# A change to a kernel

A Trainium2 kernel in raw Bass. Each change is traced through the code before it is run; then its result is given, and at the end why.

## The inputs

From the reference program:

~~~python
D_MODEL = 1024
BATCH = 1
SEQ = 256
DEPTH = 2
GRID_W = 64
CTX_LEN = 256
EPS = 1e-6
N_HEADS = 8
Q_LORA = 384
KV_LORA = 256
QK_NOPE = 64
QK_ROPE = 32
V_HEAD = 64
ROPE_BASE = 10000.0
Q_BLOCK = 128
ATTN_SCALE = (QK_NOPE + QK_ROPE) ** -0.5
HY_WIDTH = 512
HY_EMB = 17
HY_FILTER_HIDDEN = 64
HY_DECAY_MIN = -math.log(1e-2) / 1.5
HY_DECAY_MAX = -math.log(1e-2) / 0.3
D_FF = 2816
N_EXPERTS = 8
TOP_K = 2
N_DENSE = (DEPTH + 1) // 2
N_MOE = DEPTH // 2
KV_START = Q_LORA
HY_START = KV_START + KV_LORA + QK_ROPE
GATE_START = HY_START + 3 * HY_WIDTH
IN_COLS = GATE_START + 2 * D_MODEL
DEPTH_2 = 1
CHUNK = 64
LEFT_CHUNKS = 8
BAND = (LEFT_CHUNKS + 1) * CHUNK
ATT_HEADS = 8
ATT_HEAD_DIM = 64
ATT_WIDTH = ATT_HEADS * ATT_HEAD_DIM
MAX_REL = 128
LRU_WIDTH = D_MODEL
LRU_BLOCKS = 16
LRU_BLOCK = LRU_WIDTH // LRU_BLOCKS
CONV_WIDTH = 4
LRU_C = 8.0
N_SUB = 3
PROJ_SIZES = (ATT_WIDTH, ATT_WIDTH, ATT_WIDTH, LRU_WIDTH, LRU_WIDTH, D_MODEL, D_MODEL)
def setup_inputs(seed=0):
    out = dict(first_inputs(seed))
    for name, value in second_inputs(seed + 1).items():
        if name != "x":
            out[name + "_2"] = value
    return out
def setup_inputs(seed=0):
    import zlib
    import numpy as np
    out = dict(_drawn_inputs(seed))
    spreads = {}
    factors = {'ctx': 3.884,
     'norm1_g': 4.102,
     'norm2_g': 16.256,
     'q_norm_g': 8.0,
     'kv_norm_g': 8.0,
     'hy_short_b': 5.704,
     'hy_b1': 5.701,
     'hy_b2': 4.954,
     'hy_freq': 8.0,
     'hy_decay': 5.527,
     'final_g': 7.539,
     'norm_post_2': 8.615,
     'conv_b_2': 3.459,
     'lru_ba_2': 59.457,
     'lru_bx_2': 26.516}
    for name, (base, spread) in spreads.items():
        noise = np.random.default_rng([zlib.crc32(name.encode()), seed]).standard_normal(out[name].shape)
        drawn = base * np.exp(spread * noise) if base else spread * noise
        out[name] = __import__('jax').numpy.asarray(drawn.astype(out[name].dtype))
    for name, factor in factors.items():
        out[name] = (out[name] * factor).astype(out[name].dtype)
    return out
~~~

## The kernel

This version passes the check below. Parts that the changes do not touch are left out, as marked.

~~~python
import math
from contextlib import ExitStack
import numpy as np
import concourse.bass as bass
from concourse import mybir
ALU = mybir.AluOpType
ACT = mybir.ActivationFunctionType
AX = mybir.AxisListType
F32 = mybir.dt.float32
F32R = mybir.dt.float32r
U32 = mybir.dt.uint32
P = 128
D = 1024
S = 256
NC = D // P
# ... lines 16 to 19 left out
HY = 512
HYC = HY // P
EMB, FH = 17, 64
DFF = 2816
HALF = DFF // P // 2
NE = 8
KV_START = Q_LORA
HY_START = KV_START + KV_LORA + ROPE
GATE_START = HY_START + 3 * HY
# ... lines 29 to 36 left out
SPL = 3
NMODB = (2 * 6 + 9) * D // 512
# ... lines 39 to 44 stand in the diff
CAP = P
GB = DFF // 256
# ... lines 47 to 57 left out
    chunks, ends, step, rank, slot = {}, [], 0, {"A": 0, "D": 0}, 0
    last = {}
    for name, bank, owner in order:
# ... lines 61 to 80 left out
VEC = {}
# ... lines 82 to 90 left out
CST = {}
# ... lines 92 to 97 left out
class Plan:
# ... lines 99 to 110 left out
    def chunk(self, name, owner, tiles=0, mod=False):
        if mod:
            self.mod_end += [self.steps + j + 1 for j in range(NC // 2)]
            self.steps += NC // 2 - 1
        t0 = self.tiles
        t1 = t0 + tiles
        for t in range(t0, t1):
            if t % TPS == TPS - 1 and t != t1 - 1:
                self.steps += 1
                self.slot_end[t // TPS] = self.steps
        self.steps += 1
        if tiles and t1 % TPS == 0:
            self.slot_end[t1 // TPS - 1] = self.steps
        self.order += [("split", s) for s in range(-(-t0 // TPS), -(-t1 // TPS))]
        self.tiles = t1
        self.rank[owner] += 1
        self.name[name] = len(self.c)
        self.c.append(dict(name=name, owner=owner, t0=t0, t1=t1, end=self.steps, rank=self.rank[owner]))
        self.complete.append(t1 // TPS)
# ... lines 130 to 143 left out
    def passes(self):
# ... lines 145 to 159 left out
        for i in range(BANKS):
            self.c.append(dict(name=f"drained{i}", owner="D", t0=self.tiles, t1=self.tiles, end=self.steps,
# ... lines 162 to 164 left out
    def side(self):
        b = self.mods
        if b > NMODB:
            return
        self.order += [("mod", 4 * b + j) for j in range(4)] if b < NMODB else []
        if b:
            self.chunk(f"modT{b-1}", "D")
        if b < NMODB:
            self.chunk(f"mod{b}", "A", mod=True)
        self.mods = b + 1
# ... lines 175 to 179 left out
def make_plan():
    p = Plan()
    def attn(l, tiles):
# ... lines 183 to 192 left out
        if l != "B":
            names = ["S0"] + [x for i in range(n) for x in ([f"S{i+1}"] if i + 1 < n else []) + [f"PT{i}"]]
# ... lines 195 to 203 stand in the diff
        for i in range(KVC):
# ... lines 205 to 213 left out
            p.chunk(f"{L}.uv{i}", "A", 2 * 4 if i == 3 else 0)
# ... lines 215 to 227 stand in the diff
            p.side()
        for s in range(2 if l == 0 else 1):
# ... lines 230 to 233 left out
            for c in range(HYC):
                p.chunk(f"{L}.y{s}{c}", "D")
        for n in range(NC):
# ... lines 237 to 240 left out
            p.side()
# ... lines 242 to 290 left out
    p.load_at = {key: g for g, key in enumerate(p.order) if key[0] == "mod" or key[1] < p.moe["slot"]}
# ... lines 292 to 295 left out
def build(nc, io):
# ... lines 297 to 299 left out
    with ExitStack() as ctx:
        def sb(name, shape, dt=F32):
            return ctx.enter_context(nc.sbuf_tensor(name, shape, dt))
        def sem(name):
            return ctx.enter_context(nc.semaphore(name))
        raw = sb("raw", [P, RAW, SLOT])
# ... lines 306 to 312 stand in the diff
        rounded = nc.alloc_sbuf_tensor_at("rounded", [P, ARENA], F32R, offset=arena_at)
        vec = sb("vec", [P, NVEC])
        cst = sb("cst", [P, NCST])
        modT = sb("modT", [P, (12 + 12 + 18) * 4, 3])
# ... lines 317 to 323 stand in the diff
        per = M["per"]
        PC = M["chunks"]
        def view(at, n, width, dt=F32):
            v = (arena if dt is F32 else rounded)[:, at:at + n * width]
            return v.rearrange("p (n w) -> p n w", n=n)
        def C(name, a=0, b=None):
            at, w = CST[name]
            return cst[:, at + a:at + (w if b is None else b)]
        def Vv(name, a=0, b=None):
            at, w = VEC[name]
            return vec[:, at + a:at + (w if b is None else b)]
        ident, ones = C("ident"), C("ones")
# ... lines 336 to 357 left out
        hthi_ready = sem("hthi_ready")
# ... lines 359 to 364 stand in the diff
        Y_ready = sem("Y_ready")
# ... lines 366 to 385 left out
        NORMS = ["L0.n1", "L0.nkv", "L0.nq", "L0.n2", "L1.n1", "L1.nkv", "L1.nq", "L1.n2", "final",
                 "B.pre0", "B.post0", "B.pre1", "B.post1", "B.pre2", "B.post2"]
        NORM_CHUNKS = {n: KVC if "nkv" in n else QC if "nq" in n else NC for n in NORMS}
        def norm_at(label, n=0):
            return sum(NORM_CHUNKS[m] for m in NORMS[:NORMS.index(label)]) + n
# ... lines 391 to 393 left out
        def split_at(label, n=0):
# ... lines 395 to 400 stand in the diff
        def wait_free(eng, name):
            eng.wait_ge(free_of[plan[name]["owner"]], plan[name]["rank"])
        def bank(name):
            return ps[:, plan.name[name] % BANKS, :]
# ... lines 405 to 412 left out
        def pass_bank(name):
            return ps[:, PC[name]["bank"], :]
# ... lines 415 to 426 left out
        def _(sp):
            sp.dma_start(vec[:, :], io["vec"]).then_inc(consts_in, 16)
# ... lines 429 to 462 left out
            for s in range(s1 + turns * RAW, NSPLIT):
                sp.wait_ge(lo_ready, s - RAW + 1)
                sp.dma_start(raw[:, (NMOD + s) % RAW, :], io["wsplit"][s - gone]).then_inc(raw_in[(NMOD + s) % RAW], 16)
            sp.wait_ge(out_ready, 1)
            sp.dma_start(io["out"].rearrange("(c p) t -> p c t", p=P), xs[:, :, S:2 * S]).then_inc(out_done, 16)
            sp.wait_ge(out_done, 16)
        @block.tensor
        def _(pe):
            st = {"step": 0}
            def step(mm):
                mm.then_inc(pe_step, 1)
                st["step"] += 1
            def begin(name):
                c = plan.name[name]
                if c >= BANKS:
                    wait_free(pe, plan.c[c - BANKS]["name"])
            def lin(name, mov, T, norm=None):
                begin(name)
                c = plan[name]
                for i, t in enumerate(range(c["t0"], c["t1"])):
# ... lines 483 to 488 left out
                    if norm:
                        pe.wait_ge(nlo_ready, split_at(norm, i + 1))
# ... lines 491 to 525 left out
            def side():
                b = mods[0]
                if b > NMODB:
                    return
                if b:
                    mod_turn(b - 1)
                if b < NMODB:
                    mod_block(b)
                mods[0] += 1
            def attention(l, tiles, qk, vt, pT, pv_rows, bufs=2):
# ... lines 536 to 549 left out
                def out(i):
                    hp, qt, hh = items[i]
# ... lines 552 to 611 left out
            def experts(hrow):
# ... lines 613 to 616 left out
                hh, hl = view(7936, 2 * GB, P, F32R), view(10752, 2 * GB, P, F32R)
# ... lines 618 to 687 left out
                    pe.sem_inc(pe_step, per["step"])
                all_passes(pe, one, skip)
                st["step"] = M["step"] + PASSES * per["step"]
                pe.wait_ge(act_free, M["A"] + PASSES * per["A"])
# ... lines 692 to 699 stand in the diff
                qk_ = lambda k: (hH[:, k, q0:q0 + T], hL[:, k, q0:q0 + T])
                mean_square(f"{L}.n1", view(0, NC, 512), NC, 512)
                for i in range(KVC):
                    lin(f"{L}.kv{i}", allk, 512, f"{L}.n1" if i == 0 else None)
# ... lines 704 to 732 left out
                def qk(hp, qt, hh):
                    h = 2 * hp + hh
# ... lines 735 to 781 stand in the diff
                    pe.wait_ge(z_ready, l + 1)
                    for t in range(2):
                        begin(f"{L}.z{s}{t}")
                        for c in range(HYC):
                            mm = pe.transpose(bank(f"{L}.z{s}{t}")[:, c * P:(c + 1) * P],
# ... lines 787 to 789 left out
                    for f in range(4):
                        begin(f"{L}.Z{s}{f}")
                        for t in range(2):
                            mm = pe.matmul(bank(f"{L}.Z{s}{f}"), Fm[:, t, f * P:(f + 1) * P], zrow[:, t, :],
# ... lines 794 to 918 left out
                mean_square(f"B.post{j}", view(2048, NC, S), NC, S)
        def splitter(one):
            st = {"s": 0}
            def ahead(name):
                c = plan.name[name]
                done = plan.complete[c - 1] if c else 0
                cap = min(x for x in caps if x >= st["s"])
                for s in range(st["s"], min(cap, max(done + SPL, -(-plan.c[c]["t1"] // TPS)))):
                    one(s)
                    st["s"] = s + 1
# ... lines 929 to 936 left out
        def _(act):
            for name in ("cst",):
                act.dma_start(cst[:, :], io[name]).then_inc(consts_in, 16)
            act.dma_start(xs[:, :, 0:S], io["ctxT"].rearrange("(c p) t -> p c t", p=P)).then_inc(consts_in, 16)
            act.dma_start(xs[:, :, S:2 * S], io["xT"].rearrange("(c p) t -> p c t", p=P)).then_inc(consts_in, 16)
# ... lines 942 to 948 left out
            def evac(name, *ops):
                ahead(name)
                wait_chunk(act, name)
                for op in ops:
                    ins = op(bank(name))
                ins.then_inc(act_free, 1)
            def square(src, dst, n):
                act.activation(dst[:, n, :], src[:, n, :], ACT.Square).then_inc(sq_ready, 1)
            def root(label, rst):
                ahead(label)
                wait_free(act, label)
                act.activation(rst, rst, ACT.Sqrt).then_inc(std_ready, 1)
# ... lines 961 to 969 left out
            def attention(l, tiles, scale, oh):
# ... lines 971 to 976 left out
                def exps(i):
# ... lines 978 to 980 left out
                    if l == "B":
                        act.activation(pb[:, i % 4, 0:nk], pb[:, i % 4, 0:nk], ACT.Exp, bias=small[:, j:j + 1],
                                       accum_out=small[:, 2 + j:3 + j]).then_inc(exp_ready, 1)
# ... lines 984 to 986 left out
                    act.activation(pb[:, j, 0:nk], bank(f"{l}.S{i}")[:, 0:nk], ACT.Exp, bias=small[:, j:j + 1],
                                   scale=scale, accum_out=small[:, 2 + j:3 + j]).then_inc(act_free, 1)
                exps(0)
                for i in range(n + 1):
                    if i + 1 < n:
                        exps(i + 1)
                    if i < n:
# ... lines 994 to 997 left out
                        act.activation(pT[:, i % 2, 0:nk], bank(f"{l}.PT{i}")[:, 0:nk], ACT.Copy).then_inc(act_free, 1)
                    if i >= 1 and (i - 1) % 2 == 1:
# ... lines 1000 to 1002 left out
                        act.activation(oh[:, hp, qt * P:(qt + 1) * P], bank(o)[:, 0:P], ACT.Copy).then_inc(ohi_ready, 1)
# ... lines 1004 to 1053 left out
            def experts():
                xh = view(4864, NC, P, F32R)
                sg = view(6912, 2, 256)
                hh = view(7936, 2 * GB, P, F32R)
# ... lines 1058 to 1098 left out
                all_passes(act, one, skip)
                st["s"] = M["slot"] + PASSES * PSLOTS
# ... lines 1101 to 1107 stand in the diff
                b = mods[0]
                if b < NMODB:
                    if b >= 2:
                        wait_chunk(act, f"modT{b-2}")
                    if st["s"]:
                        ahead(f"mod{b}")
                    wait_chunk(act, f"mod{b}")
                    act.activation(modrow[:, b % 2, :], bank(f"mod{b}"), ACT.Copy).then_inc(act_free, 1)
# ... lines 1116 to 1131 stand in the diff
                ahead(f"{L}.kr")
                for i in range(QC):
# ... lines 1134 to 1137 left out
                root(f"{L}.nkv", arena[:, 6656:7168])
                root(f"{L}.nq", arena[:, 7168:7168 + T])
# ... lines 1140 to 1144 left out
                for i in range(4):
                    evac(f"{L}.uk{i}",
# ... lines 1147 to 1149 left out
                for i in range(4):
                    evac(f"{L}.uv{i}", lambda o: act.activation(view(8192, 4, 512)[:, i, :], o, ACT.Copy))
# ... lines 1152 to 1167 stand in the diff
                        wait_chunk(act, f"{L}.hy{c}{v}")
                    side()
                ahead(f"{L}.z00")
                for s in range(T // S):
                    u = (0 if l == 0 else 2) + s
                    act.wait_ge(o_ready, u + 1)
                    act.activation(view(0, HYC, T, F32R)[:, :, s * S:(s + 1) * S], view(9216, HYC, S), ACT.Copy)\
                       .then_inc(hyhi_ready, 1)
                for n in range(NC):
                    merge(L, n, T, view(8192, 2, T), view(9216, 2, T))
                    side()
# ... lines 1179 to 1192 left out
                if l == 1:
                    act.wait_ge(comb_ready, 1)
                    act.activation(small[:, 18:20], small[:, 16:18], ACT.Sigmoid)
                    act.activation(small[:, 20:22], small[:, 16:18], ACT.Sigmoid, scale=-1.0).then_inc(gates_ready, 1)
# ... lines 1197 to 1282 left out
        def _(dve):
# ... lines 1284 to 1288 left out
            def split_lo(s):
                dve.wait_ge(hi_ready, s + 1)
                dve.tensor_tensor(wlo[:, s % SPL, :], raw[:, load_no(s) % RAW, :], whi[:, s % SPL, :].bitcast(F32),
                                  ALU.subtract).then_inc(lo_ready, 1)
            ahead, st = splitter(split_lo)
            def evac(name, *ops):
                ahead(name)
                wait_chunk(dve, name)
                for i, op in enumerate(ops):
                    ins = op(bank(name))
                    if i < len(ops) - 1:
                        link(ins)
                ins.then_inc(dve_free, 1)
            def norm(label, dim, T, rst, n_of, src, gain, shift, h32, lo, hi, full=False):
                variance(label, dim, T, rst)
                normalise(label, T, rst, n_of, src, gain, shift, h32, lo, hi, full)
# ... lines 1305 to 1337 left out
            def rope(name, T, at, dst, head, rest):
# ... lines 1339 to 1347 left out
                dve.tensor_tensor(tb, o[96:128, 0:T], C("sin")[96:128, w], ALU.mult).then_inc(dve_free, 1)
                wait_free(dve, name)
                dve.tensor_tensor(dst[64:96, head, :], ta, tb, ALU.add).then_inc(rope_ready, 1)
                dve.wait_ge(rope_ready, at)
            def attention(l, tiles, scale, oh, ol):
# ... lines 1353 to 1359 left out
                def maxima(i):
                    hp, qt, hh = items[i]
# ... lines 1362 to 1376 left out
                def probs(i):
# ... lines 1378 to 1384 left out
                    dve.tensor_scalar(pb[:, b, 0:keys(i)], pb[:, b, 0:keys(i)], small[:, 6 + j:7 + j], None, ALU.mult)\
# ... lines 1386 to 1388 left out
                for i in range(n + 1):
# ... lines 1390 to 1393 left out
                    if i >= 1 and (i - 1) % 2 == 1:
# ... lines 1395 to 1397 left out
                        c = slice(qt * P, (qt + 1) * P)
# ... lines 1399 to 1405 stand in the diff
                big = 1.5 * 2 ** 23
                link(dve.tensor_scalar(k, x, 1 / (2 * math.pi), big, ALU.mult, ALU.add))
                link(dve.tensor_scalar(k, k, big, None, ALU.subtract))
                link(dve.scalar_tensor_tensor(out=x, in0=k, scalar=-6.28125, in1=x, op0=ALU.mult, op1=ALU.add))
                link(dve.scalar_tensor_tensor(out=x, in0=k, scalar=-(2 * math.pi - 6.28125), in1=x, op0=ALU.mult,
                                              op1=ALU.add))
                dve.tensor_scalar(x, x, 3.1415925, -3.1415925, ALU.min, ALU.max).then_inc(filt_d, 1)
            def merge(l, n, T, sga, sgh, mg, tmp, last):
                ahead(f"{l}.ga{n}")
                wait_free(dve, f"{l}.ga{n}")
                evac(f"{l}.ba{n}", lambda o: dve.tensor_tensor(mg[:, n, :], sga[:, n % 2, :], o[:, 0:T], ALU.mult))
                ahead(f"{l}.gh{n}")
                wait_free(dve, f"{l}.gh{n}")
                evac(f"{l}.bh{n}", lambda o: dve.tensor_tensor(tmp, sgh[:, n % 2, :], o[:, 0:T], ALU.mult))
# ... lines 1420 to 1425 left out
            def merged_low(k, hi, lo, mg):
                dve.wait_ge(mhi_ready, k)
                dve.tensor_tensor(lo, mg, hi.bitcast(F32), ALU.subtract).then_inc(mlo_ready, 1)
# ... lines 1429 to 1473 left out
            def route(hf):
# ... lines 1475 to 1496 left out
                dve.tensor_copy(small[:, 22:23], small[:, 21:22]).then_inc(comb_ready, 1)
# ... lines 1498 to 1505 left out
                w3 = wtab[:, 0:NE, :].rearrange("p e t -> p t e")
# ... lines 1507 to 1529 left out
            def experts():
                xh, xlo = view(4864, NC, P, F32R), view(5888, NC, P, F32R)
                sg, hid32 = view(6912, 2, 256), view(7424, 2, 256)
                hh, hl = view(7936, 2 * GB, P, F32R), view(10752, 2 * GB, P, F32R)
# ... lines 1534 to 1537 left out
                def one(q, expert):
                    def lo(s):
                        r = (M["slot"] + s) % SPL
                        dve.wait_ge(hi_ready, q * PSLOTS + (M["slot"] + s + 1))
                        dve.tensor_tensor(wlo[:, r, :], raw[:, (NMOD + M["slot"] + s) % RAW, :],
                                          whi[:, r, :].bitcast(F32), ALU.subtract).then_inc(lo_ready, 1)
                    def turned(b):
                        dve.wait_ge(hthi_ready, q * GB + (b + 1))
                        dve.tensor_tensor(hl[:, 2 * b:2 * b + 2, :], pass_bank(f"HT{b}")[:, 0:2 * P]
                                          .rearrange("p (j t) -> p j t", j=2), hh[:, 2 * b:2 * b + 2, :].bitcast(F32),
                                          ALU.subtract).then_inc(dve_free, 1)
# ... lines 1549 to 1556 left out
                    for i in range(2):
                        dve.wait_ge(xhi_ready, q * 2 + (i + 1))
                        dve.tensor_tensor(xlo[:, 4 * i:4 * i + 4, :],
                                          pass_bank(f"X{i}").rearrange("p (k t) -> p k t", k=4),
                                          xh[:, 4 * i:4 * i + 4, :].bitcast(F32), ALU.subtract).then_inc(dve_free, 1)
# ... lines 1562 to 1592 left out
            def side():
                b = mods[0] - 1
                if 0 <= b < NMODB:
                    if st["s"]:
                        ahead(f"modT{b}")
                    wait_chunk(dve, f"modT{b}")
                    o = bank(f"modT{b}").rearrange("p (q j r) -> p q r j", q=4, j=4)
                    dve.tensor_reduce(modT[:, 4 * b:4 * b + 4, :], o[:, :, 0:3, :], AX.X, ALU.add).then_inc(dve_free, 1)
                mods[0] += 1
            def add_bias(name, col, n, rs, at=0):
                wait_free(dve, f"modT{(col + n - 1) // 4}")
                for r in rs:
                    m = modT[:, col:col + n, r]
                    ins = dve.tensor_tensor(m, m, Vv(name, at, at + n), ALU.add)
# ... lines 1607 to 1610 left out
            def late_modulation():
# ... lines 1612 to 1616 left out
                for j in range(3):
                    scale_vector(7 + j, 96 + 24 * j + 8, 2, Vv("pre", 8 * j, 8 * j + 8))
# ... lines 1619 to 1626 stand in the diff
            dve.wait_ge(lam_exp, 1)
            link(dve.tensor_scalar(a, e, 2.0, None, ALU.add))
            link(dve.reciprocal(a, a))
            link(dve.tensor_tensor(a, a, e, ALU.mult))
            link(dve.tensor_tensor(s2, a, a, ALU.mult))
            link(dve.tensor_scalar(acc_, s2, 1 / 15, 1 / 13, ALU.mult, ALU.add))
            for c in (1 / 11, 1 / 9, 1 / 7, 1 / 5, 1 / 3, 1.0):
                link(dve.tensor_tensor(acc_, acc_, s2, ALU.mult))
                link(dve.tensor_scalar(acc_, acc_, c, None, ALU.add))
# ... lines 1636 to 1650 stand in the diff
                for i in range(KVC):
                    evac(f"{L}.kv{i}", lambda o: dve.tensor_copy(pkv[:, i, :], o))
# ... lines 1653 to 1656 left out
                    ins = dve.tensor_copy(kT[64:96, h, :], kT[64:96, 0, :])
                link(ins)
# ... lines 1659 to 1664 stand in the diff
                          lambda n: pkv[:, n, :], lambda n: view(11264, KVC, 512, F32R)[:, n, :],
# ... lines 1666 to 1672 left out
                    ahead(f"{L}.uv{i}")
                for h in range(NH):
# ... lines 1675 to 1700 stand in the diff
                    for v in range(3):
                        dst = x0[:, c, :] if v == 2 else U[:, v, :]
                        d3 = dst.rearrange("p (s t) -> p s t", t=S)
                        w = [Vv(f"sw{l}", 12 * j + 4 * v + c, 12 * j + 4 * v + c + 1) for j in range(3)]
                        bb = Vv(f"sb{l}", 4 * v + c, 4 * v + c + 1)
                        def o3(o):
                            return o[:, 0:T].rearrange("p (s t) -> p s t", t=S)
                        evac(f"{L}.hy{c}{v}",
# ... lines 1709 to 1713 left out
                        if v == 1:
                            wait_free(dve, f"{L}.hy{c}1")
                            ins = dve.tensor_tensor(zT[:, c, :], U[:, 0, :], U[:, 1, :], ALU.mult)
                            if c == HYC - 1:
# ... lines 1718 to 1720 left out
                    side()
                dve.wait_ge(z_ready, l + 1)
                wait_free(dve, f"{L}.hy{HYC-1}2")
                zrow, Z, Y, T1 = view(8192, 2, 512), view(14336, 4, 512), view(4096, 4, 512), view(9216, 2, 512)
                for s in range(T // S):
                    u = (0 if l == 0 else 2) + s
                    for t in range(2):
                        evac(f"{L}.z{s}{t}", lambda o: dve.tensor_copy(zrow[:, t, :], o))
# ... lines 1729 to 1734 stand in the diff
                    link(dve.tensor_tensor(Z[:, 0:2, :], Z[:, 2:4, :], KF[:, 0:2, :], ALU.mult))
                    for t in range(2):
                        dve.scalar_tensor_tensor(out=Y[:, t, :], in0=T1[:, t, :], scalar=C("negm", t, t + 1),
# ... lines 1738 to 1741 left out
                    o32, tmp = view(9216, HYC, S), view(14336, 2, S)
                    for c in range(HYC):
# ... lines 1744 to 1750 stand in the diff
                        if c == HYC - 1:
# ... lines 1752 to 1755 left out
                    dve.tensor_tensor(view(2048, HYC, T, F32R)[:, :, s * S:(s + 1) * S], o32,
                                      view(0, HYC, T, F32R)[:, :, s * S:(s + 1) * S].bitcast(F32), ALU.subtract)\
# ... lines 1758 to 1760 left out
                for n in range(NC):
                    merge(L, n, T, view(8192, 2, T), view(9216, 2, T), mg, arena[:, 14336:14336 + T], n == NC - 1)
                    side()
# ... lines 1764 to 1816 left out
            for j in range(3):
# ... lines 1818 to 1824 left out
                else:
# ... lines 1826 to 1843 left out
                    dve.tensor_copy(small[:, 91:92], small[:, 8:9]).then_inc(lru_d, 1)
# ... lines 1845 to 1872 left out
                    dve.tensor_tensor(view(7168, NC, S, F32R), aa, view(2048, NC, S, F32R).bitcast(F32),
                                      ALU.subtract).then_inc(lru_d, 1)
# ... lines 1875 to 1884 left out
                link(dve.reciprocal(rst, rst))
# ... lines 1886 to 1890 left out
            dve.tensor_copy(small[:, 92:93], small[:, 8:9]).then_inc(out_ready, 1)
        @block.gpsimd
        def _(pool):
            def hidden_low(name, T):
                L = plan.loops.get(name, dict(times=2, half=0))
                hid_h, hid_l = view(FF_AT, HALF, T, F32R).bitcast(F32), view(FF_AT + HALF * T, HALF, T, F32R)
                h32 = view(FF_AT + 2 * HALF * T + 2 * T, 2, T)
                with pool.Fori(0, L["times"]) as q:
                    for f in range(HALF):
# ... lines 1900 to 1914 stand in the diff
            pool.dma_start(arena[:, 14592:14848], io["rt"]).then_inc(rt_in, 16)
            hidden_low("B.ff0", S)
            wait_free(pool, f"B.ff0.1.d{NC-1}")
            pool.dma_start(arena[:, 9216:13312], io["bias"]).then_inc(blk_in, 16)
            pool.dma_start(arena[:, 13312:15360], io["lru"]).then_inc(blk_in, 16)
# ... lines 1920 to 1928 left out
def _constants():
    c = np.zeros((P, NCST), np.float32)
    def put(name, a, rows=slice(0, P)):
        at, w = CST[name]
# ... lines 1933 to 1940 left out
    F = np.concatenate([Fr, Fi], 1)
# ... lines 1942 to 1969 left out
    emb = np.concatenate([lin[:, None], np.cos(phase), -np.sin(phase)], -1).T
    return c, np.ascontiguousarray(emb, np.float32)
def _lay_out(i):
# ... lines 1973 to 2026 left out
    at = 0
# ... lines 2028 to 2034 left out
    def put(name, a, rows=P):
        at, w = VEC[name]
# ... lines 2037 to 2063 left out
    cst, emb = _constants()
# ... lines 2065 to 2081 left out
def kernel(**inputs):
# ... lines 2083 to 2086 left out
    io = {k[3:]: nc.dram_tensor(k, a.shape, F32, kind="ExternalInput").ap() for k, a in arrays.items()}
    io["out"] = nc.dram_tensor("out_xT", (D, S), F32, kind="ExternalOutput").ap()
# ... lines 2089 to 2091 left out
~~~

## The check

Each version is built for the chip and then run in the instruction-level simulator with its race detector on. The run must end, and the outputs must be finite and agree with the reference within bounds. A version can fail by a data race, a semaphore race, a deadlock, NaN or inf, wrong values, a read of memory that it has not written, or a refusal by the build. The simulator fills memory that was never written with NaN and refuses most reads of bytes that still belong to an earlier tile.

## Change 1, to the kernel above

~~~diff
--- before.py
+++ after.py
@@ -39,6 +39,11 @@
 NMOD = NMODB * NC // 2
 BANKS = 6
 FIRST_MOD = 4
+FILTER_STAGES = [[f"f{l}.a" for l in range(2)], [f"f{l}.b" for l in range(2)],
+                 [f"f{l}.h{t}" for l in range(2) for t in range(4)], [f"f{l}.sum" for l in range(2)],
+                 [f"f{l}.K{t}" for l in range(2) for t in range(4)]]
+FILTER_AT = (dict(w=14336, h=4096, E=6144), dict(w=8192, h=10240, E=12288))
+FILTER_NORM = (8, 96)
 HSLOTS = 3 * HALF
 HCHUNKS = 2 * HALF + NC
 HA, HD = HALF, HALF + NC
@@ -195,9 +200,10 @@
             first = p[f"{l}.S0"]["rank"]
             for k, x in enumerate(names):
                 p[f"{l}.{x}"]["rank"] = first + k
-    for b in range(FIRST_MOD):
+    for b in range(FIRST_MOD + 1):
         p.side()
-    p.side()
+        for name in FILTER_STAGES[b]:
+            p.chunk(name, "D")
     for l in range(2):
         L = f"L{l}"
         p.chunk(f"{L}.n1", "D")
@@ -215,13 +221,6 @@
         for h in range(NH):
             p.chunk(f"{L}.uq{h}", "D", QC)
         attn(L, 4 if l == 0 else 2)
-        p.chunk(f"f{l}.a", "D")
-        p.chunk(f"f{l}.b", "D")
-        for t in range(4):
-            p.chunk(f"f{l}.h{t}", "D")
-        p.chunk(f"f{l}.sum", "D")
-        for t in range(4):
-            p.chunk(f"f{l}.K{t}", "D")
         for c in range(HYC):
             for v in range(3):
                 p.chunk(f"{L}.hy{c}{v}", "D", NC)
@@ -306,7 +305,9 @@
         whi = sb("whi", [P, SPL, SLOT], F32R)
         wlo = sb("wlo", [P, SPL, SLOT], F32R)
         xs = sb("xs", [P, NC, 2 * S])
+        early_at = -(-nc.sbuf_base // 32) * 32
         hH = sb("hH", [P, NC, 2 * S], F32R)
+        early = nc.alloc_sbuf_tensor_at("early", [P, NC * 2 * S], F32, offset=early_at)
         hL = sb("hL", [P, NC, 2 * S], F32R)
         arena_at = -(-nc.sbuf_base // 32) * 32
         arena = sb("arena", [P, ARENA])
@@ -317,7 +318,7 @@
         dv = sb("dv", [P, 14, NC])
         modrow = sb("modrow", [P, 2, 512])
         passes_i = sb("passes_i", [1, 8], mybir.dt.int32)
-        small = sb("small", [P, 96])
+        small = sb("small", [P, 104])
         idx = sb("idx", [P, 8], U32)
         ps = ctx.enter_context(nc.psum_tensor("ps", [P, 8, 512], F32))
         M = plan.moe
@@ -359,6 +360,8 @@
         table_ready = sem("table_ready")
         rt_in = sem("rt_in")
         filt_in = sem("filt_in")
+        spec_out = sem("spec_out")
+        spec_in = sem("spec_in")
         filt_d = sem("filt_d")
         filt_a = sem("filt_a")
         z_ready = sem("z_ready")
@@ -395,6 +398,9 @@
             return sum(NORM_CHUNKS[m] for m in SPLIT[:SPLIT.index(label)]) + n
         ATTN = {"L0": 0, "L1": 32, "B": 48}
         LAYERS = ((0, 0, 2 * S), (1, S, S))
+        spectra = nc.dram_tensor("spectra", (2, P, 4 * HY), F32, kind="Internal").ap()
+        def filter_work(l, at, n):
+            return early[0:FH, at:at + n] if l else arena[0:FH, 16384 + at:16384 + at + n]
         block = ctx.enter_context(nc.Block())
         def wait_chunk(eng, name):
             eng.wait_ge(pe_step, plan[name]["end"])
@@ -692,8 +698,53 @@
                 pe.wait_ge(dve_free, M["D"] + PASSES * per["D"])
             pe.wait_ge(consts_in, 64)
             pe.wait_ge(cact_ready, 1)
+            def filters(stage):
+                for l in range(2):
+                    W = FILTER_AT[l]
+                    if stage == 0:
+                        pe.wait_ge(filt_in, 16 * 5 * 2)
+                        begin(f"f{l}.a")
+                        step(pe.matmul(bank(f"f{l}.a")[0:FH, 0:S], filter_work(l, 0, 64)[0:EMB],
+                                       filter_work(l, 128, 256)[0:EMB], start=True, stop=True))
+                    if stage == 1:
+                        begin(f"f{l}.b")
+                        pe.wait_ge(filt_a, 3 + l)
+                        step(pe.matmul(bank(f"f{l}.b")[0:FH, 0:S], filter_work(l, 64, 64), filter_work(l, 384, 256),
+                                       start=True, stop=True))
+                    if stage == 2:
+                        pe.wait_ge(filt_a, 5 + l)
+                        for t in range(4):
+                            begin(f"f{l}.h{t}")
+                            w3 = W["w"] + (t % 2) * 512
+                            step(pe.matmul(bank(f"f{l}.h{t}"), filter_work(l, 640 + (t // 2) * P, P),
+                                           arena[0:FH, w3:w3 + 512], start=True, stop=True))
+                    if stage == 3:
+                        begin(f"f{l}.sum")
+                        pe.wait_ge(filt_d, 7 + l)
+                        ab = view(W["w"], 4, 512)
+                        for c in range(HYC):
+                            for t in range(4):
+                                mm = pe.matmul(bank(f"f{l}.sum")[:, c:c + 1], ab[:, t, c * P:(c + 1) * P],
+                                               ones[:, 0:1], start=(t == 0), stop=(t == 3))
+                        step(mm)
+                    if stage == 4:
+                        pe.wait_ge(filt_d, 9 + l)
+                        Fm = C("F").rearrange("p (t f) -> p t f", t=2)
+                        hsum, hdif, h1 = view(W["w"], 2, 512), view(W["w"] + 1024, 2, 512), view(W["h"], 4, 512)
+                        for f in range(4):
+                            begin(f"f{l}.K{f}")
+                            o = bank(f"f{l}.K{f}")
+                            src = hsum if f < 2 else hdif
+                            for t in range(2):
+                                mm = pe.matmul(o, Fm[:, t, f * P:(f + 1) * P], src[:, t, :], start=(t == 0),
+                                               stop=(t == 1 and f != 2))
+                            if f == 2:
+                                for t in range(2):
+                                    mm = pe.matmul(o, C("alt2"), h1[:, 2 * t + 1, :], start=False, stop=(t == 1))
+                            step(mm)
             for b in range(FIRST_MOD + 1):
                 side()
+                filters(b)
             for l, q0, T in LAYERS:
                 L = f"L{l}"
                 allk = lambda k: (hH[:, k, :], hL[:, k, :])
@@ -735,47 +786,12 @@
                     nk = S if l == 0 and qt < 2 else 2 * S
                     return qT[0:QD, h, qt * P:(qt + 1) * P], kT[0:QD, h, 0:nk], nk
                 attention(L, T // P, qk, view(8192, 4, 512), view(15360, 2, 512), view(14336, 2, 512))
-                pe.wait_ge(filt_in, 16 * 5 * (l + 1))
-                fw = 16384
-                begin(f"f{l}.a")
-                step(pe.matmul(bank(f"f{l}.a")[0:FH, 0:S], arena[0:EMB, fw:fw + 64], arena[0:EMB, fw + 128:fw + 384],
-                               start=True, stop=True))
-                begin(f"f{l}.b")
-                pe.wait_ge(filt_a, 3 * l + 2)
-                step(pe.matmul(bank(f"f{l}.b")[0:FH, 0:S], arena[0:FH, fw + 64:fw + 128],
-                               arena[0:FH, fw + 384:fw + 640], start=True, stop=True))
-                pe.wait_ge(filt_a, 3 * l + 3)
-                for t in range(4):
-                    begin(f"f{l}.h{t}")
-                    step(pe.matmul(bank(f"f{l}.h{t}"), arena[0:FH, fw + 640 + (t // 2) * P:fw + 640 + (t // 2 + 1) * P],
-                                   arena[0:FH, 14336 + (t % 2) * 512:14336 + (t % 2 + 1) * 512], start=True, stop=True))
-                begin(f"f{l}.sum")
-                pe.wait_ge(filt_d, 5 * l + 4)
-                ab = view(14336, 4, 512)
-                for c in range(HYC):
-                    for t in range(4):
-                        mm = pe.matmul(bank(f"f{l}.sum")[:, c:c + 1], ab[:, t, c * P:(c + 1) * P], ones[:, 0:1],
-                                       start=(t == 0), stop=(t == 3))
-                step(mm)
-                pe.wait_ge(filt_d, 5 * l + 5)
-                Fm = C("F").rearrange("p (t f) -> p t f", t=2)
-                hsum, hdif, h1 = view(14336, 2, 512), view(15360, 2, 512), view(4096, 4, 512)
-                for f in range(4):
-                    begin(f"f{l}.K{f}")
-                    o = bank(f"f{l}.K{f}")
-                    src = hsum if f < 2 else hdif
-                    for t in range(2):
-                        mm = pe.matmul(o, Fm[:, t, f * P:(f + 1) * P], src[:, t, :], start=(t == 0),
-                                       stop=(t == 1 and f != 2))
-                    if f == 2:
-                        for t in range(2):
-                            mm = pe.matmul(o, C("alt2"), h1[:, 2 * t + 1, :], start=False, stop=(t == 1))
-                    step(mm)
                 for c in range(HYC):
                     for v in range(3):
                         lin(f"{L}.hy{c}{v}", qk_, T)
                     side()
                 zT, zrow, Z, Y = view(0, HYC, T), view(8192, 2, 512), view(14336, 4, 512), view(4096, 4, 512)
+                Fm = C("F").rearrange("p (t f) -> p t f", t=2)
                 G = C("G").rearrange("p (f t) -> p f t", f=4)
                 for s in range(T // S):
                     u = (0 if l == 0 else 2) + s
@@ -1101,7 +1117,7 @@
             act.wait_ge(consts_in, 64)
             act.activation(Vv("c3"), Vv("c3"), ACT.Silu).then_inc(cact_ready, 1)
             act.wait_ge(lam_abs, 1)
-            e_lam = arena[:, 8256:8264]
+            e_lam = small[:, 32:40]
             act.activation(e_lam, e_lam, ACT.Exp).then_inc(lam_exp, 1)
             mods = [0]
             def side():
@@ -1116,16 +1132,30 @@
                 mods[0] = b + 1
             for b in range(FIRST_MOD + 1):
                 side()
+                if b == 0:
+                    for l in range(2):
+                        act.wait_ge(filt_d, 1 + l)
+                        W = FILTER_AT[l]
+                        for t in range(2):
+                            ins = act.activation(view(W["E"], 2, 1024)[:, t, :], arena[:, W["w"] + 1024:W["w"] + 2048],
+                                                 ACT.Exp, scale=C("negt", t, t + 1))
+                        ins.then_inc(filt_a, 1)
+                if b < 2:
+                    for l in range(2):
+                        act.wait_ge(filt_d, 3 + 2 * b + l)
+                        r = filter_work(l, (384, 640)[b], S)
+                        act.activation(r, r, ACT.Sin).then_inc(filt_a, 1)
             for l, q0, T in LAYERS:
                 L = f"L{l}"
                 if l == 0:
                     for n in range(NC):
                         square(xs, view(0, NC, 512), n)
-                root(f"{L}.n1", arena[:, 4096:4608])
+                root(f"{L}.n1", early[:, 3584:4096] if l == 0 else arena[:, 4096:4608])
                 his(f"{L}.n1", NC, lambda n: view(0, NC, 512)[:, n, :], lambda n: hH[:, n, :],
                     lambda r, n: x_scale(L, 0, r, n)[1], 2)
                 for i in range(KVC):
                     ahead(f"{L}.kv{i}")
+                act.wait_ge(spec_out, 32)
                 for i in range(KVC):
                     wait_free(act, f"{L}.kv{i}")
                     square(view(15360, KVC, 512), view(4096, KVC, 512), i)
@@ -1152,16 +1182,6 @@
                 for h in range(NH):
                     ahead(f"{L}.uq{h}")
                 attention(L, T // P, SCALE, view(10240, 4, T, F32R))
-                ahead(f"f{l}.a")
-                act.wait_ge(filt_d, 5 * l + 1)
-                for t in range(2):
-                    ins = act.activation(view(8192, 2, 1024)[:, t, :], arena[:, 15360:16384], ACT.Exp,
-                                         scale=C("negt", t, t + 1))
-                ins.then_inc(filt_a, 1)
-                for i, at in enumerate((384, 640)):
-                    act.wait_ge(filt_d, 5 * l + 2 + i)
-                    r = arena[0:FH, 16384 + at:16384 + at + S]
-                    act.activation(r, r, ACT.Sin).then_inc(filt_a, 1)
                 for c in range(HYC):
                     for v in range(3):
                         ahead(f"{L}.hy{c}{v}")
@@ -1399,7 +1419,7 @@
                         dve.tensor_tensor(ol[:, hp, c], bank(o)[:, 0:P], oh[:, hp, c].bitcast(F32), ALU.subtract)\
                            .then_inc(dve_free, 1)
             def sine_argument(name, l, i, at, tmp):
-                x, k = arena[0:FH, 16384 + at:16384 + at + S], arena[0:FH, 16384 + tmp:16384 + tmp + S]
+                x, k = filter_work(l, at, S), filter_work(l, tmp, S)
                 evac(name, lambda o: dve.tensor_scalar(x, o[0:FH, 0:S], Vv(f"fb{i}{l}")[0:FH, :], Vv(f"freq{l}")[0:FH, :],
                                                        ALU.add, ALU.mult))
                 wait_free(dve, name)
@@ -1619,8 +1639,36 @@
                     link(dve.scalar_tensor_tensor(out=dv[:, 10 + j, :], in0=modT[:, 112 + 24 * j:120 + 24 * j, 2],
                                                   scalar=(0.5, 1.0, 0.5)[j], in1=Vv("post", 8 * j, 8 * j + 8),
                                                   op0=ALU.mult, op1=ALU.mult))
+            def filters(stage):
+                for l in range(2):
+                    W = FILTER_AT[l]
+                    h = view(W["h"], 4, 512)
+                    if stage == 0:
+                        sine_argument(f"f{l}.a", l, 1, 384, 640)
+                    if stage == 1:
+                        sine_argument(f"f{l}.b", l, 2, 640, 384)
+                    if stage == 2:
+                        dve.wait_ge(filt_a, 1 + l)
+                        E = view(W["E"], 4, 512)
+                        for t in range(4):
+                            evac(f"f{l}.h{t}", lambda o: dve.scalar_tensor_tensor(
+                                out=h[:, t, :], in0=o, scalar=C("h1m", t // 2, t // 2 + 1) if t % 2 else 1.0,
+                                in1=E[:, t, :], op0=ALU.mult, op1=ALU.mult))
+                        wait_free(dve, f"f{l}.h3")
+                        dve.scalar_tensor_tensor(out=view(W["w"], 4, 512), in0=h, scalar=-1.0, in1=h, op0=ALU.mult,
+                                                 op1=ALU.max).then_inc(filt_d, 1)
+                    if stage == 3:
+                        at = FILTER_NORM[l]
+                        evac(f"f{l}.sum", lambda o: dve.reciprocal(small[:, at:at + HYC], o[:, 0:HYC]))
+                        h4 = arena[:, W["h"]:W["h"] + 2048].rearrange("p (t w c) -> p t w c", t=2, w=2)
+                        dve.tensor_tensor(view(W["w"], 2, 512), h4[:, :, 0, :], h4[:, :, 1, :], ALU.add)
+                        dve.tensor_tensor(view(W["w"] + 1024, 2, 512), h4[:, :, 0, :], h4[:, :, 1, :], ALU.subtract)\
+                           .then_inc(filt_d, 1)
+                    if stage == 4:
+                        for f in range(4):
+                            evac(f"f{l}.K{f}", lambda o: dve.tensor_copy(view(W["E"], 4, 512)[:, f, :], o))
             dve.wait_ge(consts_in, 64)
-            a, e, s2, acc_ = (arena[:, 8192 + 64 * i:8200 + 64 * i] for i in range(4))
+            a, e, s2, acc_ = (small[:, 24 + 8 * i:32 + 8 * i] for i in range(4))
             dve.tensor_scalar(dv[:, 13, :], Vv("lam"), -1.0, 0.0, ALU.mult, ALU.max)
             link(dve.scalar_tensor_tensor(out=a, in0=Vv("lam"), scalar=-1.0, in1=Vv("lam"), op0=ALU.mult, op1=ALU.max))
             dve.tensor_scalar(e, a, -1.0, None, ALU.mult).then_inc(lam_abs, 1)
@@ -1636,15 +1684,21 @@
             link(dve.tensor_tensor(acc_, acc_, a, ALU.mult))
             link(dve.scalar_tensor_tensor(out=acc_, in0=acc_, scalar=2.0, in1=dv[:, 13, :], op0=ALU.mult, op1=ALU.add))
             link(dve.tensor_scalar(dv[:, 13, :], acc_, -8.0, None, ALU.mult))
+            dve.wait_ge(filt_in, 16 * 5 * 2)
+            for l in range(2):
+                dec = arena[:, FILTER_AT[l]["w"] + 1024:FILTER_AT[l]["w"] + 2048]
+                dve.scalar_tensor_tensor(out=dec, in0=dec, scalar=-1.0, in1=dec, op0=ALU.mult, op1=ALU.max)\
+                   .then_inc(filt_d, 1)
             for b in range(FIRST_MOD + 1):
                 side()
+                filters(b)
             add_bias("bm0", 0, 16, (0, 1))
             for r in range(2):
                 scale_vector(r, 8, r, Vv("n10"))
             for l, q0, T in LAYERS:
                 L = f"L{l}"
                 hf = view(0, NC, 512)
-                norm(f"{L}.n1", D, 512, arena[:, 4096:4608], NC, lambda n: xs[:, n, :],
+                norm(f"{L}.n1", D, 512, early[:, 3584:4096] if l == 0 else arena[:, 4096:4608], NC, lambda n: xs[:, n, :],
                      lambda r, n: x_scale(L, 0, r, n)[0], lambda r, n: x_scale(L, 0, r, n)[1],
                      lambda n: hf[:, n, :], lambda n: hL[:, n, :], lambda n: hH[:, n, :])
                 pkv, pq = view(15360, KVC, 512), view(8192, QC, T)
@@ -1659,6 +1713,7 @@
                 for i in range(QC):
                     evac(f"{L}.q{i}", lambda o: dve.tensor_copy(pq[:, i, :], o[:, 0:T]))
                 rkv, rq = arena[:, 6656:7168], arena[:, 7168:7168 + T]
+                dve.wait_ge(spec_out, 32)
                 variance(f"{L}.nkv", KV_LORA, 512, rkv)
                 variance(f"{L}.nq", Q_LORA, T, rq)
                 normalise(f"{L}.nkv", 512, rkv, KVC, lambda n: pkv[:, n, :], lambda r, n: Vv(f"kvn{l}", n, n + 1), None,
@@ -1675,26 +1730,7 @@
                     rope(f"{L}.uq{h}", T, for_l + 2 + h, qT, h, True)
                 oh, ol = view(10240, 4, T, F32R), view(12288, 4, T, F32R)
                 attention(L, T // P, SCALE, oh, ol)
-                dve.wait_ge(filt_in, 16 * 5 * (l + 1))
-                dec = arena[:, 15360:16384]
-                dve.scalar_tensor_tensor(out=dec, in0=dec, scalar=-1.0, in1=dec, op0=ALU.mult, op1=ALU.max).then_inc(filt_d, 1)
-                sine_argument(f"f{l}.a", l, 1, 384, 640)
-                sine_argument(f"f{l}.b", l, 2, 640, 384)
-                hh, E = view(4096, 4, 512), view(8192, 4, 512)
-                dve.wait_ge(filt_a, 3 * l + 1)
-                for t in range(4):
-                    evac(f"f{l}.h{t}", lambda o: dve.scalar_tensor_tensor(
-                        out=hh[:, t, :], in0=o, scalar=C("h1m", t // 2, t // 2 + 1) if t % 2 else 1.0, in1=E[:, t, :],
-                        op0=ALU.mult, op1=ALU.mult))
-                wait_free(dve, f"f{l}.h3")
-                dve.scalar_tensor_tensor(out=view(14336, 4, 512), in0=hh, scalar=-1.0, in1=hh, op0=ALU.mult, op1=ALU.max).then_inc(filt_d, 1)
-                evac(f"f{l}.sum", lambda o: dve.reciprocal(small[:, 8:12], o[:, 0:HYC]))
-                h4 = arena[:, 4096:6144].rearrange("p (t w c) -> p t w c", t=2, w=2)
-                dve.tensor_tensor(view(14336, 2, 512), h4[:, :, 0, :], h4[:, :, 1, :], ALU.add)
-                dve.tensor_tensor(view(15360, 2, 512), h4[:, :, 0, :], h4[:, :, 1, :], ALU.subtract).then_inc(filt_d, 1)
                 KF = view(6144, 4, 512)
-                for f in range(4):
-                    evac(f"f{l}.K{f}", lambda o: dve.tensor_copy(KF[:, f, :], o))
                 zT, x0 = view(0, HYC, T), view(2048, HYC, T)
                 U = view(16384, 2, T)
                 for c in range(HYC):
@@ -1729,6 +1765,7 @@
                     for f in range(4):
                         evac(f"{L}.Z{s}{f}", lambda o: dve.tensor_copy(Z[:, f, :], o))
                     wait_free(dve, f"{L}.Z{s}3")
+                    dve.wait_ge(spec_in, 16 * (l + 1))
                     dve.tensor_tensor(T1, Z[:, 2:4, :], KF[:, 2:4, :], ALU.mult)
                     dve.tensor_tensor(Y[:, 2:4, :], Z[:, 0:2, :], KF[:, 2:4, :], ALU.mult)
                     link(dve.tensor_tensor(Y[:, 0:2, :], Z[:, 0:2, :], KF[:, 0:2, :], ALU.mult))
@@ -1744,7 +1781,7 @@
                         zc, xc = zT[:, c, s * S:(s + 1) * S], x0[:, c, s * S:(s + 1) * S]
                         link(dve.tensor_scalar(tmp[:, 0, :], zc, Vv(f"hb{l}", c, c + 1), None, ALU.mult))
                         evac(f"{L}.y{s}{c}", lambda o: dve.scalar_tensor_tensor(
-                            out=tmp[:, 1, :], in0=o[:, 0:S], scalar=small[:, 8 + c:9 + c], in1=tmp[:, 0, :],
+                            out=tmp[:, 1, :], in0=o[:, 0:S], scalar=small[:, FILTER_NORM[l] + c:FILTER_NORM[l] + c + 1], in1=tmp[:, 0, :],
                             op0=ALU.mult, op1=ALU.add))
                         wait_free(dve, f"{L}.y{s}{c}")
                         ins = dve.tensor_tensor(o32[:, c, :], tmp[:, 1, :], xc, ALU.mult)
@@ -1900,15 +1937,22 @@
                         pool.wait_ge(hidhi_ready, q * HALF + (L["half"] * HALF + f + 1))
                         pool.tensor_tensor(hid_l[:, f, :], h32[:, f % 2, :], hid_h[:, f, :], ALU.subtract)\
                             .then_inc(hidlo_ready, 1)
+            for l in range(2):
+                pool.dma_start(filter_work(l, 0, 64)[0:EMB], io["fw1"][l]).then_inc(filt_in, 16)
+                pool.dma_start(filter_work(l, 64, 64), io["fw2"][l]).then_inc(filt_in, 16)
+                pool.dma_start(filter_work(l, 128, 256)[0:EMB], io["emb"]).then_inc(filt_in, 16)
+                w = FILTER_AT[l]["w"]
+                pool.dma_start(arena[0:FH, w:w + 1024], io["fw3"][l]).then_inc(filt_in, 16)
+                pool.dma_start(arena[:, w + 1024:w + 2048], io["decay"][l:l + 1, :].broadcast_to([P, 1024]))\
+                    .then_inc(filt_in, 16)
+            for l in range(2):
+                wait_free(pool, f"f{l}.K3")
+                E = FILTER_AT[l]["E"]
+                pool.dma_start(spectra[l], arena[:, E:E + 2048]).then_inc(spec_out, 16)
+            pool.wait_ge(spec_out, 32)
             for l, q0, T in LAYERS:
                 wait_free(pool, f"L{l}.O{len(attention_order('', T // P)) // 2 - 1}")
-                fw = 16384
-                pool.dma_start(arena[0:EMB, fw:fw + 64], io["fw1"][l]).then_inc(filt_in, 16)
-                pool.dma_start(arena[0:FH, fw + 64:fw + 128], io["fw2"][l]).then_inc(filt_in, 16)
-                pool.dma_start(arena[0:EMB, fw + 128:fw + 384], io["emb"]).then_inc(filt_in, 16)
-                pool.dma_start(arena[0:FH, 14336:15360], io["fw3"][l]).then_inc(filt_in, 16)
-                pool.dma_start(arena[:, 15360:16384], io["decay"][l:l + 1, :].broadcast_to([P, 1024]))\
-                    .then_inc(filt_in, 16)
+                pool.dma_start(arena[:, 6144:8192], spectra[l]).then_inc(spec_in, 16)
                 if l == 0:
                     hidden_low("L0.ff", T)
             wait_free(pool, f"L1.bh{NC-1}")
~~~

### Trace

**Step 1. Hunks in order.**
- FILTER_STAGES, FILTER_AT and FILTER_NORM are new constants.
- make_plan: the filter chunks `f{l}.*` move out of the layers into the five leading `side()` turns, one stage per turn.
- `early`: an F32 alias [P, 4096] at hH's offset.
- `small` goes from 96 to 104 columns.
- New semaphores `spec_out` and `spec_in`; new Internal DRAM tensor `spectra`; new helper `filter_work`.
- PE: `filters(stage)` after each leading side; the old filter block goes; `Fm` is re-made in the layer.
- ACT: e_lam moves to small[32:40]; exponentials and sines move to turns 0 and 1; the L0.n1 root goes to early[3584:4096]; there is a wait on spec_out 32. The old block, with its `ahead(f"{l}.a")` call, goes.
- DVE: `filters(stage)`, lambda temporaries in small, decay absolute values up front, waits on spec_out and spec_in, the new norm column, the old block gone.
- Pool: all ten filter loads come first, spectra are written out, and one reload is done per layer.

**Step 2. Arena ranges.** Do the two filters collide? Layer 0 has w 14336:16384, h 4096:6144, E 6144:8192 and work 16384:17280. Layer 1 has w 8192:10240, h 10240:12288, E 12288:14336 and work early[0:896]. These are disjoint. The L0.n1 squares use 0:4096, which none of them touches. The lambda temporaries left 8192 onward, where layer 1's w now lands; DVE's `small[:, 24 + 8 * i:32 + 8 * i]` with i=1 is 32:40, the same range ACT uses.

**Step 3. early against hH.** The range early[3584:4096] is hH[:, 7, :]. ACT's `his` writes hH[7] from hf[7], and hf[7] is made from the rst in that range. The wait inside `his` is in omitted lines. With n rising to 7, the last printed reader of rst is the norm that feeds hf[7], so nothing printed breaks it. Layer 1's work at early[0:896] is last read by the f1.h matmuls, whose banks DVE evacuates before it reaches the norm.

**Step 4. Counts.** filt_in: ten loads, 160, and both waiters ask for `16 * 5 * 2`, the full sum. filt_d: decay 1, 2; a 3, 4; b 5, 6; h 7, 8; sums 9, 10. ACT waits 1+l, then 3+2b+l, which gives 3, 4, 5, 6. PE waits 7+l and 9+l. filt_a: E 1, 2; first sine 3, 4; second sine 5, 6. PE waits 3+l and 5+l, and DVE waits 1+l. Every number agrees with its producer. spec_out is waited at 32, the full sum of its two transfers. spec_in is 16 and 32, and the second load is issued only after L1's last O, which DVE reaches after meeting 16. The DMA page of the Trainium skill says only the full count means the data has landed, and these waits take the full count.

**Step 5. Plan order against engines.** The plan gives mod0, f0.a, f1.a, modT0, mod1, f0.b, f1.b, and so on. PE issues `side()` then `filters(b)` with l outside t, which is the same. DVE evacuates in the same order, so the ranks match. Eight h chunks over six banks need frees from f0.h, which DVE gives in order.

**Step 6. What does the first DVE evacuation drag in?** `sine_argument` calls `evac(name, ...)`, and evac begins with `ahead(name)`, without a guard. Inside:
`done = plan.complete[c - 1] if c else 0`
`for s in range(st["s"], min(cap, max(done + SPL, -(-plan.c[c]["t1"] // TPS))))`.
For f0.a, c is 1. mod0 has no tiles, so complete[0] = 0 // TPS = 0 and done is 0. t1 is 0, and SPL is 3. The range is 0 to min(cap, 3), so `split_lo(0)` is issued at once. Its first line is `dve.wait_ge(hi_ready, s + 1)`, a wait for 1. DVE is a single instruction stream, so the f0.a evacuation sits behind that wait.

Could cap be 0? cap is the smallest caps entry not below st["s"]; an entry of 0 would hold st["s"] at 0 for good, and no split would ever be made. So cap is at least 1, and at least split 0 is attempted.

**Step 7. Who raises hi_ready to 1?** split_lo takes whi[s % SPL], the rounded high part, and waits hi_ready for it. ACT has its own `ahead(name)` in `evac` and `root`; the definition of its split is in omitted lines 942 to 948. ACT's stream from the start, as printed:
- Silu, then the lambda Exp.
- `side()` for b=0: the guard `if st["s"]: ahead(f"mod{b}")`. st["s"] is 0, so nothing is split; then mod0 is copied.
- `act.wait_ge(filt_d, 1 + l)` for 1 and 2: DVE's decay instructions come before any evac, so both pass, and E is made.
- `act.wait_ge(filt_d, 3 + 2 * b + l)` with b=0, l=0: a wait for 3.

filt_d 3 is the last instruction of sine_argument for f0.a on DVE, after the evac. So ACT waits for DVE's first sine argument, and DVE waits in split_lo(0) for ACT's first split.

The next ACT call to `ahead` that is not guarded by st["s"] is `root(f"{L}.n1", ...)`, after all five turns. The old filter block opened on ACT with `ahead(f"f{l}.a")`; its replacement in turn 0 has no such call.

**Step 8. Can the circle be broken elsewhere?** Might another engine make the high part? PE passes f0.a and f1.a, then in turn 1 reaches `pe.wait_ge(filt_a, 3)`, ACT's sine, and stops there too. Pool waits for f0.K3. SP loads and makes no high part. The guards `if st["s"]` on both ACT's and DVE's side turns show that splitting was meant to start only after these turns; before the change DVE first split at L0.n1, where ACT's root also calls `ahead` before its wait. An unprinted ACT split in 942 to 948 would have to advance st["s"] first, and nothing printed shows one.

A second brake exists: in p.order, mods 0 to 19 precede split 0. If RAW is below 20, its load also depends on PE consuming mods it can no longer reach. RAW's value is left out, so this is not counted.

**Step 9. Remaining places.** Norm columns: layer 0 holds small[8:12] across L0's attention, whose printed columns end at 6+j, with j presumably 0 or 1. Layer 1 holds 96:100, which is inside 104. E is written out only after K3 is freed, and later writers at 6656 and 12288 follow spec_out 32. The growth of 32 bytes is small. Operands keep the kinds of the removed block.

**Step 10. Weighing.** The sums, ranges and counts close. The circle of steps 6 and 7 is met at the first filter evacuation on every schedule: DVE needs hi_ready 1, ACT needs filt_d 3, and each stands before the instruction that would serve the other. The remaining doubt lies in the omitted lines of ACT's splitter and in caps. The forecast is that the run stops there, with no output written.

Verdict before the run: it deadlocks (chance of passing: 9 in 100).

### Result

The version deadlocked.

~~~text
DeadlockException: Deadlock detected!
simulate(): machine quiescent with 26 timeline(s) still parked — deadlock:
  core 0 I-1237: parked on SemWait { wait: SyncWait { sync_type: semaphore, id: 138, ant_name: Some("filt_a"), wait_mode: sem_ge_imm, wait_value: Some(3), wait_reg: None }, receive_overhead_ns: 29 }
  core 0 I-13353: parked on SemWait { wait: SyncWait { sync_type: semaphore, id: 137, ant_name: Some("filt_d"), wait_mode: sem_ge_imm, wait_value: Some(3), wait_reg: None }, receive_overhead_ns: 8 }
  core 0 I-16995: parked on SemWait { wait: SyncWait { sync_type: semaphore, id: 111, ant_name: Some("hi_ready"), wait_mode: sem_ge_imm, wait_value: Some(1), wait_reg: None }, receive_overhead_ns: 7 }
[cut]
~~~

## Trying a fix

Steps 6 and 7 found this fault. The parked waits match their circle: `hi_ready` 1 is DVE's `split_lo(0)` inside `evac`, `filt_d` 3 is ACT's first sine, and `filt_a` 3 is PE's stage 1. The message is cut after these. The repair must keep DVE's first split out of the filter turns.

~~~diff
--- before.py
+++ after.py
@@ -1313,5 +1313,6 @@
             ahead, st = splitter(split_lo)
             def evac(name, *ops):
-                ahead(name)
+                if st["s"] or name[:2] not in ("f0", "f1"):
+                    ahead(name)
                 wait_chunk(dve, name)
                 for i, op in enumerate(ops):
~~~

During the leading turns `st["s"]` is 0, so the evacuations of `f0` and `f1` chunks issue no split, as in both `side` functions, and `filt_d` can reach 3. The filter chunks carry no tiles, so splitting resumes at L0.n1 with unchanged counts. That start likely rests on an `ahead` in the left-out `variance`. The hidden risk is a race around `early`, the reused arena or `small`; the printed ranges and waits speak for a pass. Chance of passing: 72 in 100.

The patched version passed the check.

The run confirms that with no split before the filter evacuations the program ends, and that `early`, `small` and the reused arena show no race or wrong value in the simulator; the patched version was not run on a chip. The patch cures the fault and gives up nothing of the change: ACT split nothing in those turns either. The forecast's reliance on an `ahead` in the left-out `variance` stays a guess at its place.

## Why change 1 failed

An engine must not wait on work that its partner has placed behind a wait for this engine's own later work. The rule comes from the code: each engine runs one stream in order, and DVE's split needs ACT's. A chip would hang too (not run); the hang page of the Trainium skill lists unsatisfiable semaphore waits.

Before the change the filters ran inside the layers, after both engines had begun to split, and ACT's filter block opened with its own `ahead(f"f{l}.a")`.

The trace in hindsight. The forecast before the run was right, by the real cause. Steps 6 and 7 decided it.

Step 8 is false in "If RAW is below 20, its load also depends on PE consuming mods it can no longer reach". PE stops in turn 1 after `side()`, so mods 0 to 7 are already issued. Split 0 is load 20 and reuses the slot of load 20 - RAW; that is beyond reach only for RAW of 12 or less. The step did not rest its verdict on it. Step 1 also misquotes the dropped ACT call, which is `ahead(f"f{l}.a")`, as Step 7 has it.

The doubt about `caps` and ACT's splitter in left-out lines is settled: a wait on `hi_ready` for 1 is parked. Step 3's `his` wait stays on left-out lines; the patched version keeps that code and passes.

To carry over. When chunks move ahead of the point where two engines first share split work, check every helper call they carry, such as `ahead` inside `evac`, for waits on the partner, and check that the partner makes its matching call before its own wait, or that neither engine makes the call there.
